# A change to a kernel

A Trainium2 kernel in raw Bass. Each change is traced through the code before it is run; then its result is given, and at the end why.

## The inputs

From the reference program:

~~~python
D_MODEL = 1024
BATCH = 1
SEQ = 512
DEPTH = 2
GRID_W = 64
CTX_LEN = 256
MIX_WIDTH = D_MODEL
NA_HEADS = 6
NA_HEAD_DIM = 64
NA_WIDTH = NA_HEADS * NA_HEAD_DIM
NA_WIN_H = 8
NA_WIN_W = 16
NA_QBLOCK = 16
NA_STRIP = NA_QBLOCK + NA_WIN_W
DIFF_HEADS = 4
DIFF_QK_DIM = 48
DIFF_V_DIM = 2 * DIFF_QK_DIM
DIFF_WIDTH = DIFF_HEADS * DIFF_V_DIM
DIFF_QBLOCK = 128
ROPE_BASE = 10000.0
CONV_WIDTH = MIX_WIDTH - NA_WIDTH - DIFF_WIDTH
CONV_TAPS = 31
COL_SPLITS = (NA_WIDTH, NA_WIDTH, DIFF_WIDTH, DIFF_WIDTH,
              NA_WIDTH, NA_WIDTH, DIFF_WIDTH, DIFF_WIDTH,
              CONV_WIDTH, CONV_WIDTH, CONV_WIDTH)
IN_COLS = 4 * NA_WIDTH + 4 * DIFF_WIDTH + 3 * CONV_WIDTH
EPS = 1e-6
NEG_INF = -1e30
CHUNK = 64
NORM_EPS = 1e-6
FFN_HALF = 0.5
D_FF = 2816
A_HEAD_DIM = 64
A_WIDTH = D_MODEL // 2
A_HEADS = A_WIDTH // A_HEAD_DIM
W_LORA = 64
A_LORA = 64
G_LORA = 128
GN_EPS = 64e-5
A_PROJ = 3 * A_WIDTH + W_LORA + A_LORA + G_LORA
B_WIDTH = D_MODEL // 2
B_BLOCKS = 8
def setup_inputs(seed=0):
    out = dict(first_inputs(seed))
    for name, value in second_inputs(seed + 1).items():
        if name != "x":
            out[name + "_2"] = value
    return out
def setup_inputs(seed=0):
    import zlib
    import numpy as np
    out = dict(_drawn_inputs(seed))
    spreads = {}
    factors = {'na_rpb': 8.0,
     'diff_lq1': 3.847,
     'diff_lk1': 3.18,
     'conv_b': 3.907,
     'conv_ln_b': 6.978,
     'l0_k_k_2': 34.151,
     'l0_k_a_2': 4.872,
     'l0_lnx_b_2': 5.23,
     'l0_gate_a_b_2': 8.0,
     'l0_gate_x_b_2': 8.0,
     'l0_ffn2_post_g_2': 3.397,
     'l1_ffn1_post_g_2': 3.596,
     'l1_ffn2_pre_g_2': 3.256,
     'l1_ffn2_post_g_2': 4.622,
     'l1_mix_post_g_2': 3.031}
    for name, (base, spread) in spreads.items():
        noise = np.random.default_rng([zlib.crc32(name.encode()), seed]).standard_normal(out[name].shape)
        drawn = base * np.exp(spread * noise) if base else spread * noise
        out[name] = __import__('jax').numpy.asarray(drawn.astype(out[name].dtype))
    for name, factor in factors.items():
        out[name] = (out[name] * factor).astype(out[name].dtype)
    return out
~~~

## The kernel

This version passes the check below. Parts that the changes do not touch are left out, as marked.

~~~python
import math
from contextlib import ExitStack
import numpy as np
import concourse.bass as bass
from concourse import mybir
P = 128
D = 1024
DT = D // P
T = 512
TC = 256
TA = T + TC
DEPTH = 2
# ... lines 13 to 16 left out
DF_HEADS, DF_QK = 4, 48
# ... lines 18 to 21 left out
PAD = TAPS // 2
# ... lines 23 to 27 left out
A_W = 512
RW_HEADS = 8
HD = 64
CH = 128
NCH = T // CH
LEVELS = [1, 2, 4, 8, 16, 32, 64]
SB_HEADS = 16
EPS = 1e-6
GN_EPS = 64e-5
# ... lines 37 to 43 left out
def column_table():
# ... lines 45 to 51 left out
        names += [(f + "_pre", 8), (f + "_post", 8)]
    names += [("mu", 14), ("w0", 4), ("a0", 4), ("k_k", 4), ("k_a", 4), ("r_k", 4), ("lnx_g", 4),
              ("lnx_b", 4), ("rconv_w", 16), ("rconv_b", 4), ("ga_b", 4), ("gx_b", 4), ("lam", 4)]
    at, out = 0, {}
    for name, n in names:
        out[name] = (at, n)
        at += n
    return out, at
# ... lines 60 to 66 stand in the diff
def weight_order():
    def groups(l, gs, ctx):
        for g in gs:
            for m in range(4 if g in (2, 6, 7) else 3):
                yield (f"w_in{l}", IN_PIECE[g][m], True)
    for l in range(DEPTH):
        if l == 0:
            for c in range(24):
                yield (f"w_mod{l}", c, False)
        yield from groups(l, NA_GROUPS, l == 0)
        yield from groups(l, LATE_GROUPS, l == 0)
        if l == 0:
            for c in range(24):
                yield ("w_mod1", c, False)
        for c in range(16):
            yield (f"w_out{l}", c, True)
    for name in ("l0_ffn1", "mix0", "l0_ffn2", "l1_ffn1", "mix1", "l1_ffn2"):
        if name == "mix0":
            for c in range(22):
                yield ("l0_w_in", c, True)
            for c in range(8):
                yield ("l0_w_out", c, True)
# ... lines 89 to 105 left out
class Engine:
    def __init__(self, sem):
        self.sem, self.count, self.items, self.reached = sem, 0, [], {}
    def wait(self, after):
        for tok in after:
            if tok is None:
                continue
            sem, value = tok
            if self.reached.get(id(sem), 0) < value:
                self.reached[id(sem)] = value
                self.items.append(lambda e, s=sem, v=value: e.wait_ge(s, v))
    def do(self, fn, after=(), signal=True):
        self.wait(after)
        if signal:
            self.count += 1
            self.items.append(lambda e: fn(e).then_inc(self.sem, 1))
            return (self.sem, self.count)
        self.items.append(fn)
        return None
# ... lines 125 to 127 left out
    def dma(self, out, in_, queue, after=()):
        self.wait(after)
        queue[1] += 16
        s = queue[0]
        self.items.append(lambda e: e.dma_start(out, in_).then_inc(s, 16))
        return (s, queue[1])
# ... lines 134 to 138 left out
        self.buffers, self.n, self.left = buffers, 0, [()] * len(buffers)
    def take(self):
        held = 0
        while self.left[self.n % len(self.buffers)] is None:
            self.n += 1
            held += 1
            assert held < len(self.buffers), "every buffer is held"
        i = self.n % len(self.buffers)
        self.n += 1
        free, self.left[i] = self.left[i], None
        return i, self.buffers[i], list(free)
    def leave(self, i, *tokens):
        self.left[i] = tokens
    def free(self):
        return self.left[self.n % len(self.buffers)] is not None
def build(nc, ins, out_dram, upto=None, probe_dram=None):
# ... lines 155 to 158 left out
    ADD, SUB, MUL, MAX, MIN = ALU.add, ALU.subtract, ALU.mult, ALU.max, ALU.min
    ctx = ExitStack()
    with ctx:
        def sb(name, shape, dtype=f32):
# ... lines 163 to 171 left out
        h_at = nc.sbuf_base
# ... lines 173 to 176 left out
        banks = Ring([pairs[i // 2][:, 512 * (i % 2):512 * (i % 2) + 512] for i in range(8)])
        pe, dve, act, pool, sp = (Engine(sem(n)) for n in ("s_pe", "s_dve", "s_act", "s_pool", "s_sp"))
        raws, splits = Ring(raw_sb), Ring(split_sb)
        raw_q = [[sem(f"s_raw{i}"), 0] for i in range(N_RAW)]
        const_q, par_q, x_q, out_q, gate_q, lora_q, level_q = (
            [sem(n), 0] for n in ("s_const", "s_par", "s_x", "s_out", "s_gate", "s_lora", "s_levels"))
        rpb_q = [[sem(f"s_rpb{i}"), 0] for i in range(2)]
        def C(name, rows=P):
            at, n = CONSTS[name]
            return const[0:rows, at:at + n]
        def col(name, i=0, n=1, rows=P, base=0):
            at = COLUMNS[name][0] + i
            return par[base:base + rows, at:at + n]
        ident, ones, head_ones = C("ident"), C("ones"), C("head_ones")
        class Area:
            made = 0
            def __init__(self, at=None, size=WORK):
                self.at = work_at if at is None else at
# ... lines 195 to 200 stand in the diff
                assert self.at <= self.end, (self.at - self.end) / 4
                return t[tuple(slice(None) for _ in range(len(shape) + 1))]
        def h_tensors():
            area = Area(h_at)
            return area.take(DT, TA, dtype=f32r), area.take(DT, TA, dtype=f32r)
        def fence():
            ends = [e.last for e in (pe, dve, act, pool)]
            for e in (dve, act, pool):
                e.wait(ends)
            return ends
        const_in = sp.dma(const[:, :], ins["const"], const_q)
        par_in = sp.dma(par[:, :], ins["par"], par_q)
        x_in = sp.dma(x_sb[:, :, :], ins["xt"], x_q)
        loaded = [const_in, par_in]
        for e in (dve, act, pool, pe):
            e.wait(loaded)
        order = list(weight_order())
        at = {"dma": 0, "split": 0, "use": 0}
        arriving, prepared = {}, {}
        def issue_loads():
            while at["dma"] < len(order) and raws.free():
                name, index, _ = order[at["dma"]]
                dram = ins[name][index]
# ... lines 224 to 226 left out
        def split_next():
# ... lines 228 to 232 left out
            else:
# ... lines 234 to 236 left out
                t_lo = tt(pool, lo[:, 0:w], raw[:, 0:w], hi[:, 0:w].bitcast(f32), SUB, after=[t_hi, tok] + free)
# ... lines 238 to 250 left out
        def mm(out, lhsT, rhs, first, last, after=(), signal=None):
            signal = last if signal is None else signal
            return pe.do(lambda e: e.matmul(out, lhsT, rhs, start=first, stop=last, skip_group_check=True),
                         after, signal)
        def mm3(out, w_hi, w_lo, z_hi, z_lo, first, last, after=(), signal=None):
# ... lines 256 to 262 left out
        def tt(e, out, a, b, op, after=()):
            return e.do(lambda g: g.tensor_tensor(out, a, b, op), after)
        def ts(e, out, a, s1, op0, s2=None, op1=None, after=()):
            if op1 is None:
                return e.do(lambda g: g.tensor_scalar(out, a, s1, None, op0), after)
            return e.do(lambda g: g.tensor_scalar(out, a, s1, s2, op0, op1), after)
        def stt(out, a, s, b, op0, op1, after=()):
            return dve.do(lambda g: g.scalar_tensor_tensor(out, a, s, b, op0, op1), after)
        def copy(e, out, a, after=()):
            if e is act:
                return act.do(lambda g: g.activation(out, a, ACT.Copy), after)
            return e.do(lambda g: g.tensor_copy(out, a), after)
        def fn(out, a, f, after=(), scale=1.0, bias=None, accum=None):
            kw = {}
            if bias is not None:
                kw["bias"] = bias
            if accum is not None:
                kw["accum_out"] = accum
            return act.do(lambda g: g.activation(out, a, f, scale=scale, **kw), after)
        def memset(e, out, v, after=()):
            return e.do(lambda g: g.memset(out, v), after)
        def recip(out, a, after=()):
            return dve.do(lambda g: g.reciprocal(out, a), after)
# ... lines 286 to 296 left out
        def mean_square(tiles, n, ring, after, rows=P):
# ... lines 298 to 305 left out
        def rstd_of(out, i, bank, t_mm, n, n_feat, after=(), rows=P, eps=0):
            eps_ap = const[0:rows, CONSTS["eps"][0] + eps:CONSTS["eps"][0] + eps + 1]
            t = fn(out, bank[0:rows, 0:n], ACT.Sqrt, after=[t_mm] + list(after), scale=1.0 / n_feat, bias=eps_ap)
            banks.leave(i, t)
            return recip(out, out, after=[t])
# ... lines 311 to 383 left out
        def split_into(hi, lo, src, after, e_hi=None, e_lo=None):
            t_hi = copy(e_hi or act, hi, src, after=after)
            return [t_hi, tt(e_lo or pool, lo, src, hi.bitcast(f32), SUB, after=[t_hi] + list(after))]
        def project_out(names_of, k_tiles, total, y, sq, after, add=False, last=True):
# ... lines 388 to 425 left out
        def transpose(out, in_, after=(), signal=False):
            k = in_.shape[0]
            return pe.do(lambda e: e.transpose(out, in_, ident[0:k, 0:k]), after, signal)
        def modulation(l, area, filler=None):
# ... lines 430 to 551 left out
        def late_stage(l, total, area, mix, h, h_ready, mod_area):
# ... lines 553 to 627 left out
            def fill(n):
                for _ in range(n):
                    next(taps, None)
# ... lines 631 to 682 left out
            for (c0, c1) in spans(total):
# ... lines 684 to 695 left out
                for m in range(2):
                    yy = y[:, m, at_:at_ + w]
                    t1 = stt(yy, yy, col(f"ln_g{l}", m), rs[:, 0:w], MUL, MUL, after=[t])
                    t1 = fn(yy, yy, ACT.Silu, after=[t1], bias=col(f"ln_b{l}", m))
                    tt(dve, mix[:, 7 + m, c0:c1], yy, mix[:, 7 + m, c0:c1], MUL, after=[t1])
        def first_layer(l, total, x_toks):
# ... lines 702 to 717 left out
            ends = fence()
            h_area = Area(h_at)
# ... lines 720 to 727 left out
            sq = Ring([area.take(T) for _ in range(2)])
# ... lines 729 to 737 left out
        def ffn(name, f, x_toks):
            ends = fence()
# ... lines 740 to 745 left out
            hi, lo = h
            ends = fence()
# ... lines 748 to 750 left out
            sq = Ring([area.take(T) for _ in range(2)])
            for half in range(2):
                gate = {}
                def consume(m, c0, c1, b, t):
# ... lines 755 to 759 left out
                    r, sg_t, t1 = gate.pop(j)
                    k, a_t, free = act_r.take()
# ... lines 762 to 764 left out
                    t_lo = tt(dve, a_lo[:, j, :], a_t, a_hi[:, j, :].bitcast(f32), SUB, after=[t_hi] + a_free)
# ... lines 766 to 769 left out
                sums = project_out(lambda m: [(name + f"_w_out{half}", 2 * m, FFN_K[0]),
                                              (name + f"_w_out{half}", 2 * m + 1, FFN_K[1])],
                                   [(a_hi[:, k, :], a_lo[:, k, :]) for k in range(n_half)], T, y, sq, [dve.last],
                                   add=(half == 1), last=(half == 1))
            return add_normed(T, lambda j, s: half_g[:, f, j:j + 1], y, sums, Area(mark))
        def even_mixer(x_toks):
            ends = fence()
            h, h_ready = norm(T, lambda j, s: col("l0_mix_pre", j), None, x_toks, ends, Area())
            fence()
            area = Area()
            pa = area.take(14, T + 1)
            mixed = area.take(8, T)
            z = memset(pool, pa[:, :, 0:1], 0.0)
            at_rw = area.at
            tmp = Ring([area.take(T) for _ in range(2)])
            def into_pa(base):
                def go(m, c0, c1, b, t):
                    i = base + m
                    t = copy(act, pa[:, i, 1:T + 1], b, after=[t])
                    r, d, free = tmp.take()
                    t1 = tt(pool, d, pa[:, i, 0:T], pa[:, i, 1:T + 1], SUB, after=[t, z] + free)
                    t2 = stt(pa[:, i, 1:T + 1], d, col("mu", i), pa[:, i, 1:T + 1], MUL, ADD, after=[t1])
                    tmp.leave(r, t2)
                    return t
                return go
            names = [("l0_w_in", c) for c in range(22)]
            project(names[:14], P, h, h_ready, T, into_pa(0))
# ... lines 797 to 806 stand in the diff
            t = fn(c8[:, 0:4], c8[:, 0:4], ACT.Exp, after=[t], scale=-1.0)
            t = fn(c8[:, 0:4], c8[:, 0:4], ACT.Ln, after=[t], bias=ones[:, 0:1])
# ... lines 809 to 921 stand in the diff
            k_area = pa[:, 4:8, 1:T + 1]
# ... lines 923 to 967 stand in the diff
                        b0 = 64 * g
                        t = mm(bank[:, n * P:(n + 1) * P], ar[b0:b0 + 64, 0, n, cs], b_t[b0:b0 + 64, n, cs],
                               True, True, after=free)
                    xs, xts = x_m[:, 4 * g:4 * g + 4, :], xt_m[:, 4 * g:4 * g + 4, :]
# ... lines 972 to 1065 stand in the diff
                banks.leave(i, t)
            ends = fence()
            return out_of_mixer("l0_w_out", mixed, ends, "l0_mix_post", Area(at_rw))
        def out_of_mixer(w_name, z, ends, gain, area):
            h_area = Area(h_at)
            z_hi, z_lo = h_area.take(8, T, dtype=f32r), h_area.take(8, T, dtype=f32r)
            y = h_area.take(DT, T)
            t_in = []
            for k in range(8):
                t_in += split_into(z_hi[:, k, :], z_lo[:, k, :], z[:, k, :], ends, e_lo=dve if k % 2 else pool)
            sq = Ring([area.take(T) for _ in range(2)])
            sums = project_out(lambda m: [(w_name, m, 8)], [(z_hi[:, k, :], z_lo[:, k, :]) for k in range(8)],
                               T, y, sq, t_in)
            return add_normed(T, lambda j, s: col(gain, j), y, sums, area)
        def stick_breaking(x_toks):
            ends = fence()
            h, h_ready = norm(T, lambda j, s: col("l1_mix_pre", j), None, x_toks, ends, Area())
            fence()
            area = Area()
# ... lines 1085 to 1087 left out
            project(names[:16], P, h, h_ready, T, lambda m, c0, c1, b, t:
                    ts(dve, qk[:, m, :], b, HD ** -0.5 if m < 8 else 1.0, MUL, after=[t]))
            project(names[16:], P, h, h_ready, T, to_tokens(v, P, T, vt))
            ready = [act.last, dve.last, pe.last]
            for e in (act, dve, pool):
                e.wait(ready)
# ... lines 1094 to 1101 left out
            def block(tiles, j):
                i, at_ = at_j[j]
# ... lines 1104 to 1108 left out
            def scores(h):
                b0, tile = 64 * (h % 2), h // 2
# ... lines 1111 to 1153 left out
            def values(h):
                i_a, at_t, t_at = heads.pop(h)
                b0 = 64 * (h % 2)
# ... lines 1157 to 1170 left out
            ends = fence()
# ... lines 1172 to 1184 left out
        sp.wait([done])
# ... lines 1186 to 1201 left out
def constants():
    f = np.float32
    out = np.zeros((P, N_CONST), f)
    def put(name, v):
        at, n = CONSTS[name]
        out[:v.shape[0], at:at + n] = v
# ... lines 1208 to 1212 left out
    half = 24
    for b in range(0, 96, half):
# ... lines 1215 to 1217 left out
    put("rot", rot)
    put("half", (np.arange(96) >= DF_QK).astype(f)[:, None])
    put("eps", np.tile(np.array([[EPS, GN_EPS]], f), (P, 1)))
    t = np.arange(T)
    inv = (f(10000.0) ** (-np.arange(0, 24, 2, dtype=f) / f(24))).astype(f)
    cs, sn = np.zeros((96, T), f), np.zeros((96, T), f)
    for q in range(2):
        for part, pos in ((0, t // GRID_W), (1, t % GRID_W)):
            ang = (pos.astype(f)[None, :] * inv[:, None]).astype(f)
            for hh in range(2):
                o = q * 48 + part * 24 + hh * 12
                cs[o:o + 12], sn[o:o + 12] = np.cos(ang), np.sin(ang)
    put("cos", cs)
    put("sin", sn)
    qc = GRID_W - 1 - np.arange(P) % GRID_W
    st = np.clip(qc - WIN_W // 2, 0, GRID_W - WIN_W)
    kc = np.arange(GRID_W)
    ok = (kc[None, :] >= st[:, None]) & (kc[None, :] < st[:, None] + WIN_W)
# ... lines 1236 to 1242 stand in the diff
    return out
def level_mask(n):
    i, j = np.arange(P)[:, None] // n, np.arange(P)[None, :] // n
    m = ((i % 2 == 1) & (j == i - 1)).astype(np.float32)
    return m, m.T
def lay_out(inp):
    f = np.float32
    I = {k: np.asarray(v) for k, v in inp.items()}
# ... lines 1251 to 1254 left out
    def put(name, v, rows=P):
        at, n = COLUMNS[name]
        par[:v.shape[0], at:at + n] = v
    def cols(v):
        return v.reshape(-1, P).T
    for l in range(DEPTH):
        put(f"b_mod{l}", cols(I["b_mod"][l]))
        put(f"g_pre{l}", cols(I["g_pre"][l]))
        put(f"g_post{l}", cols(I["g_post"][l]))
        put(f"subln{l}", I["diff_subln_g"][l][:, None])
        put(f"conv_w{l}", I["conv_w"][l].reshape(TAPS, 2, P).transpose(2, 1, 0).reshape(P, 2 * TAPS))
# ... lines 1266 to 1273 left out
        for g, at in IN_PIECE.items():
# ... lines 1275 to 1296 left out
        for half in range(2):
# ... lines 1298 to 1322 left out
    at = 0
# ... lines 1324 to 1328 left out
def kernel(**inputs):
# ... lines 1330 to 1333 left out
    ins = {n: nc.dram_tensor(f"in_{n}", a.shape, mybir.dt.float32, kind="ExternalInput").ap()
# ... lines 1335 to 1341 left out
~~~

## The check

Each version is built for the chip and then run in the instruction-level simulator with its race detector on. The run must end, and the outputs must be finite and agree with the reference within bounds. A version can fail by a data race, a semaphore race, a deadlock, NaN or inf, wrong values, a read of memory that it has not written, or a refusal by the build. The simulator fills memory that was never written with NaN and refuses most reads of bytes that still belong to an earlier tile.

## Change 1, to the kernel above

~~~diff
--- before.py
+++ after.py
@@ -60,7 +60,7 @@
 COLUMNS, N_COLUMNS = column_table()
 CONSTS, N_CONST = {}, 0
 for _name, _n in (("ident", 128), ("ones", 128), ("head_ones", 128), ("rot", 96), ("half", 1), ("eps", 2),
-                  ("cos", 512), ("sin", 512), ("na_mask", 64), ("upper", 256), ("lower", 128),
+                  ("cos", 512), ("sin", 512), ("na_mask", 64), ("upper", 256), ("pick", 128),
                   ("suffix", 128), ("minus", 128), ("turn", 128)):
     CONSTS[_name] = (N_CONST, _n)
     N_CONST += _n
@@ -195,6 +195,8 @@
                 self.end = (h_at + 4 * 2 * DT * TA) if at is not None and at < work_at else work_at + 4 * WORK
             def take(self, *shape, dtype=f32):
                 Area.made += 1
+                import traceback
+                if Area.made in (141,142,143): print(Area.made, shape, traceback.extract_stack()[-2].line, traceback.extract_stack()[-3].line)
                 t = nc.alloc_sbuf_tensor_at(f"area{Area.made}", [P, *shape], dtype, offset=self.at)
                 self.at += 4 * int(np.prod(shape))
                 self.at += -self.at % 32
@@ -797,10 +799,23 @@
             project(names[14:], P, h, h_ready, T,
                     lambda m, c0, c1, b, t: copy(act if m % 2 else dve, mixed[:, m, :], b, after=[t]))
             t_pa = [act.last, dve.last, pool.last]
+            ends = fence()
+            h_area = Area(h_at)
+            ar = h_area.take(2, 4, T)
+            b_t, k_t = h_area.take(4, T), h_area.take(4, T)
+            v_c = h_area.take(A_W)
+            lora = h_area.take(2, T)
+            state, state_mid = h_area.take(4, HD), h_area.take(4, HD)
+            gw = h_area.take(2, 4 * HD)
+            xc, a_t, u_t = (h_area.take(T) for _ in range(3))
+            w2, a2, g2 = lora[0:64, 0, :], lora[64:128, 0, :], lora[:, 1, :]
             area = Area(at_rw)
-            xc, a_t, u_t, tm = area.take(T), area.take(T), area.take(T), area.take(T)
-            gw = area.take(2, 4 * HD)
-            t_gw = sp.dma(gw.rearrange("p a b -> p (a b)"), ins["gate_w"], gate_q, after=t_pa)
+            glo = area.take(T)
+            tot = area.take(4, 3 * NCH)
+            levels = area.take(14, P)
+            tok_l = sp.dma(lora.rearrange("p a b -> p (a b)"), ins["lora"], lora_q, after=ends)
+            t_gw = sp.dma(gw.rearrange("p a b -> p (a b)"), ins["gate_w"], gate_q, after=ends)
+            tok_v = sp.dma(levels.rearrange("p a b -> p (a b)"), ins["levels"], level_q, after=ends)
             lam = col("lam", 0, 4)
             c8 = small[:, C8:C8 + 16]
             t = fn(c8[:, 0:4], lam, ACT.Abs)
@@ -809,113 +824,131 @@
             t1 = ts(dve, c8[:, 4:8], lam, -1.0, MUL, 0.0, MAX)
             t1 = tt(dve, c8[:, 8:12], c8[:, 0:4], c8[:, 4:8], ADD, after=[t, t1])
             t_c8 = ts(dve, c8[:, 12:16], c8[:, 8:12], -8.0, MUL, after=[t1])
+            def rglru(free):
+                tm = pa[:, 13, 1:T + 1]
+                t_end = list(free)
+                for p in range(4):
+                    xb, gb = mixed[:, p, :], mixed[:, 4 + p, :]
+                    t = ts(dve, xc, xb, col("rconv_w", 4 * p + 3), MUL, col("rconv_b", p), ADD, after=t_end)
+                    yield
+                    for k in range(3):
+                        s = 3 - k
+                        t = stt(xc[:, s:T], xb[:, 0:T - s], col("rconv_w", 4 * p + k), xc[:, s:T], MUL, ADD,
+                                after=[t])
+                        yield
+                    outs = []
+                    for g, bias in ((0, "ga_b"), (1, "gx_b")):
+                        i, bank, bfree = banks.take()
+                        for b0 in (0, 64):
+                            tg = mm(bank[b0:b0 + 64, :], gw[b0:b0 + 64, g, p * HD:(p + 1) * HD], xc[b0:b0 + 64],
+                                    True, True, after=[t, t_gw] + bfree)
+                        tg = fn(a_t if g == 0 else u_t, bank[:, :], ACT.Sigmoid, after=[tg] + t_end, bias=col(bias, p))
+                        banks.leave(i, tg)
+                        outs.append(tg)
+                    yield
+                    t1 = ts(dve, a_t, a_t, c8[:, 12 + p:13 + p], MUL, after=outs + [t_c8])
+                    t5 = tt(dve, u_t, u_t, xc, MUL, after=[outs[1]])
+                    t2 = fn(tm, a_t, ACT.Tanh, after=[t1] + t_end, scale=-1.0)
+                    t3 = fn(a_t, a_t, ACT.Exp, after=[t2])
+                    yield
+                    t4 = tt(dve, xb, a_t, a_t, MUL, after=[t3])
+                    yield
+                    t4 = stt(tm, xb, 1.0, tm, ADD, MUL, after=[t4, t2])
+                    t4 = fn(tm, tm, ACT.Sqrt, after=[t4])
+                    yield
+                    t5 = tt(dve, u_t, u_t, tm, MUL, after=[t4, t5])
+                    yield
+                    t5 = dve.do(lambda g_, o=xb, a=a_t, b=u_t: g_.tensor_tensor_scan(o, a, b, 0.0, MUL, ADD),
+                                [t5, t3])
+                    t6 = fn(tm, gb, ACT.Square, after=[t5])
+                    yield
+                    t6 = ts(dve, tm, tm, 0.044715, MUL, 1.0, ADD, after=[t6])
+                    yield
+                    t6 = tt(dve, tm, tm, gb, MUL, after=[t6])
+                    t6 = fn(tm, tm, ACT.Tanh, after=[t6], scale=math.sqrt(2.0 / math.pi))
+                    yield
+                    t6 = stt(tm, tm, 1.0, gb, ADD, MUL, after=[t6])
+                    yield
+                    t6 = stt(gb, tm, 0.5, xb, MUL, MUL, after=[t6])
+                    t_end = [t6]
+                    yield
+            chunk_at = area.at
+            lo, root = area.take(T), area.take(T)
+            wt, at_ = area.take(4, T), area.take(4, T)
+            start = area.take(NCH, CH + 1)
+            decays = [(area.take(NCH, CH + 1), area.take(NCH, CH + 1)) for _ in range(2)]
+            pick = C("pick")
+            t_start = memset(pool, start, 0.0)
+            t_start = memset(pool, start[:, :, 0:1], 1.0, after=[t_start])
+            t_zero = [memset(pool, d[:, :, 0:1], 0.0) for two in decays for d in two]
+            t_lo = [fn(lo[0:64], pa[0:64, 12, 1:T + 1], ACT.Tanh), copy(act, lo[64:128], pa[64:128, 12, 1:T + 1])]
+            t_glo = fn(glo, pa[:, 13, 1:T + 1], ACT.Sigmoid)
+            t_w, t_a, t_kk, t_sq = [], [], [], []
             for p in range(4):
-                xb = mixed[:, p, :]
-                t = ts(dve, xc, xb, col("rconv_w", 4 * p + 3), MUL, col("rconv_b", p), ADD,
-                       after=t_pa + [act.last, dve.last, pe.last])
-                for k in range(3):
-                    s = 3 - k
-                    t = stt(xc[:, s:T], xb[:, 0:T - s], col("rconv_w", 4 * p + k), xc[:, s:T], MUL, ADD, after=[t])
-                outs = []
-                for g, bias in ((0, "ga_b"), (1, "gx_b")):
-                    i, bank, free = banks.take()
-                    for b0 in (0, 64):
-                        tg = mm(bank[b0:b0 + 64, :], gw[b0:b0 + 64, g, p * HD:(p + 1) * HD], xc[b0:b0 + 64], True, True,
-                                after=[t, t_gw] + free)
-                    dst = a_t if g == 0 else u_t
-                    tg = fn(dst, bank[:, :], ACT.Sigmoid, after=[tg, dve.last], bias=col(bias, p))
-                    banks.leave(i, tg)
-                    outs.append(tg)
-                t1 = ts(dve, a_t, a_t, c8[:, 12 + p:13 + p], MUL, after=outs + [t_c8])
-                t2 = fn(tm, a_t, ACT.Tanh, after=[t1], scale=-1.0)
-                t3 = fn(a_t, a_t, ACT.Exp, after=[t2])
-                t4 = tt(dve, xb, a_t, a_t, MUL, after=[t3])
-                t4 = stt(tm, xb, 1.0, tm, ADD, MUL, after=[t4, t2])
-                t4 = fn(tm, tm, ACT.Sqrt, after=[t4])
-                t5 = tt(dve, u_t, u_t, xc, MUL, after=[outs[1]])
-                t5 = tt(dve, u_t, u_t, tm, MUL, after=[t4, t5])
-                t5 = dve.do(lambda g_, o=xb, a=a_t, b=u_t: g_.tensor_tensor_scan(o, a, b, 0.0, MUL, ADD),
-                            [t5, t3])
-                gb = mixed[:, 4 + p, :]
-                t6 = fn(tm, gb, ACT.Square, after=[t5])
-                t6 = ts(dve, tm, tm, 0.044715, MUL, 1.0, ADD, after=[t6])
-                t6 = tt(dve, tm, tm, gb, MUL, after=[t6])
-                t6 = fn(tm, tm, ACT.Tanh, after=[t6], scale=math.sqrt(2.0 / math.pi))
-                t6 = stt(tm, tm, 1.0, gb, ADD, MUL, after=[t6])
-                t6 = stt(gb, tm, 0.5, xb, MUL, MUL, after=[t6])
-            ends = fence()
-            h_area = Area(h_at)
-            ar = h_area.take(2, 4, T)
-            b_t, k_t = h_area.take(4, T), h_area.take(4, T)
-            v_all = h_area.take(NCH, A_W)
-            lora = h_area.take(2, T)
-            tok_l = sp.dma(lora.rearrange("p a b -> p (a b)"), ins["lora"], lora_q, after=ends)
-            w2, a2, g2 = lora[0:64, 0, :], lora[64:128, 0, :], lora[:, 1, :]
-            def v_tok(c, h):
-                return v_all[:, c, h * HD:(h + 1) * HD]
-            area = Area(at_rw)
-            glo = area.take(T)
-            tot = area.take(4, 2 * NCH)
-            levels = area.take(14, P)
-            tok_v = sp.dma(levels.rearrange("p a b -> p (a b)"), ins["levels"], level_q, after=ends)
-            chunk_at = area.at
-            lo = area.take(T)
-            sc = [area.take(T) for _ in range(4)]
-            pb = area.take(NCH, CH + 1)
-            ones_row = area.take(CH)
-            t = fn(lo[0:64], pa[0:64, 12, 1:T + 1], ACT.Tanh)
-            t = copy(act, lo[64:128], pa[64:128, 12, 1:T + 1])
-            t = fn(glo, pa[:, 13, 1:T + 1], ACT.Sigmoid)
-            t_one = memset(pool, ones_row, 1.0)
-            t_pb = memset(pool, pb[:, :, 0:1], 1.0)
-            ready = [t, t_one, t_pb]
+                i, bank, free = banks.take()
+                t = mm(bank[:, :], w2[:, p * P:(p + 1) * P], lo[0:64], True, True, after=free + [tok_l] + t_lo)
+                t_w.append(fn(wt[:, p, :], bank[:, :], ACT.Sigmoid, after=[t], bias=col("w0", p)))
+                banks.leave(i, t_w[p])
+                i, bank, free = banks.take()
+                t = mm(bank[:, :], a2[:, p * P:(p + 1) * P], lo[64:128], True, True, after=free)
+                t_a.append(fn(at_[:, p, :], bank[:, :], ACT.Sigmoid, after=[t], bias=col("a0", p)))
+                banks.leave(i, t_a[p])
+                t_kk.append(ts(dve, b_t[:, p, :], pa[:, 4 + p, 1:T + 1], col("k_k", p), MUL))
+                t_sq.append(fn(k_t[:, p, :], b_t[:, p, :], ACT.Square, after=[t_kk[p]]))
+            def per_head(src, after):
+                i, bank, free = banks.take()
+                for p in range(4):
+                    t = mm(bank[32 * p:32 * p + 32, :], head_ones[:, 48:80], src(p), True, True,
+                           after=free + [after[p]], signal=True)
+                return i, bank, t
+            def to_heads(v, p, after):
+                i, bank, free = banks.take()
+                return i, bank, mm(bank[:, :], pick[32 * p:32 * p + 32, :], v[32 * p:32 * p + 32], True, True,
+                                   after=free + after)
+            i, bank, t = per_head(lambda p: k_t[:, p, :], t_sq)
+            t = fn(root, bank[:, :], ACT.Sqrt, after=[t])
+            banks.leave(i, t)
+            t = ts(dve, root, root, 1e-12, MAX, after=[t])
+            t = recip(root, root, after=[t])
+            for p in range(4):
+                i, bank, t2 = to_heads(root, p, [t])
+                t_kk[p] = tt(dve, b_t[:, p, :], b_t[:, p, :], bank[:, :], MUL, after=[t2])
+                banks.leave(i, t_kk[p])
             def by_chunk(v):
                 return v.rearrange("p (c n) -> p c n", c=NCH)
-            t_first = None
+            def each_token(v):
+                return v.rearrange("p (c n) -> p c n", n=1).broadcast_to((P, NCH, CH + 1))
+            d_free = [[], []]
             for p in range(4):
                 r, k, v = (pa[:, 4 * q + p, 1:T + 1] for q in range(3))
-                wt, at_, kk, km = sc
-                i, bank, free = banks.take()
-                tm_ = mm(bank[:, :], w2[:, p * P:(p + 1) * P], lo[0:64], True, True, after=free + [tok_l] + ready)
-                t1 = fn(wt, bank[:, :], ACT.Sigmoid, after=[tm_, dve.last, pool.last], bias=col("w0", p))
-                banks.leave(i, t1)
-                i, bank, free = banks.take()
-                tm_ = mm(bank[:, :], a2[:, p * P:(p + 1) * P], lo[64:128], True, True, after=free)
-                t2 = fn(at_, bank[:, :], ACT.Sigmoid, after=[tm_], bias=col("a0", p))
-                banks.leave(i, t2)
-                t1 = fn(wt, wt, ACT.Exp, after=[t1], scale=-math.exp(-0.5))
-                t3 = ts(dve, kk, k, col("k_k", p), MUL, after=[t1, pe.last])
-                t4 = fn(km, kk, ACT.Square, after=[t3])
-                i, bank, free = banks.take()
-                t4 = mm(bank[:, :], head_ones, km, True, True, after=free + [t4])
-                t4 = fn(km, bank[:, :], ACT.Sqrt, after=[t4])
-                banks.leave(i, t4)
-                t4 = ts(dve, km, km, 1e-12, MAX, after=[t4])
-                t4 = recip(km, km, after=[t4])
-                t4 = tt(dve, kk, kk, km, MUL, after=[t4])
-                for c in range(NCH):
-                    t5 = dve.do(lambda g, c=c: g.tensor_tensor_scan(pb[:, c, 1:CH + 1], wt[:, c * CH:(c + 1) * CH],
-                                                                    ones_row, 1.0, MUL, MUL),
-                                [t1, t_one, t_pb] + ([t_first] if t_first else []))
-                t5 = copy(dve, tot[:, p, 0:NCH], pb[:, :, CH // 2], after=[t5])
-                t5 = recip(tot[:, p, NCH:2 * NCH], tot[:, p, 0:NCH], after=[t5])
-                for c in range(NCH):
-                    t6 = ts(dve, pb[:, c, :], pb[:, c, :], tot[:, p, NCH + c:NCH + c + 1], MUL, after=[t5])
-                t7 = copy(dve, tot[:, p, NCH:2 * NCH], pb[:, :, CH], after=[t6])
-                t8 = stt(by_chunk(ar[:, 0, p, :]), by_chunk(kk), -1.0, pb[:, :, 0:CH], MUL, MUL, after=[t4, t7])
-                t9 = tt(dve, by_chunk(ar[:, 1, p, :]), by_chunk(r), pb[:, :, 1:CH + 1], MUL, after=[t7])
-                t10 = recip(pb[:, :, 1:CH + 1], pb[:, :, 1:CH + 1], after=[t9, t8])
-                t11 = tt(dve, kk, kk, at_, MUL, after=[t8, t2])
-                t12 = tt(dve, by_chunk(b_t[:, p, :]), by_chunk(kk), pb[:, :, 1:CH + 1], MUL, after=[t10, t11])
-                t13 = ts(dve, at_, at_, -1.0, ADD, col("k_a", p), MUL, after=[t11])
-                t13 = stt(k, at_, 1.0, k, ADD, MUL, after=[t13, t3])
-                t14 = tt(dve, by_chunk(k_t[:, p, :]), by_chunk(k), pb[:, :, 1:CH + 1], MUL, after=[t10, t13])
-                t_first = memset(dve, pb[:, :, 0:1], 1.0, after=[t14])
+                dec, inv = decays[p % 2]
+                kk, a_p = b_t[:, p, :], at_[:, p, :]
+                td = []
+                for d, sign in ((dec, -1.0), (inv, 1.0)):
+                    t = fn(d[:, :, 1:CH + 1], by_chunk(wt[:, p, :]), ACT.Exp,
+                           after=[t_w[p]] + t_zero + d_free[p % 2], scale=sign * math.exp(-0.5))
+                    td.append(dve.do(lambda g, d=d: g.tensor_tensor_scan(
+                        d.rearrange("p c n -> p (c n)"), d.rearrange("p c n -> p (c n)"),
+                        start.rearrange("p c n -> p (c n)"), 0.0, MUL, ADD), [t, t_start]))
+                mid, end, inv_mid = (tot[:, p, n * NCH:(n + 1) * NCH] for n in range(3))
+                t1 = copy(dve, mid, dec[:, :, CH // 2], after=td)
+                t2 = copy(dve, inv_mid, inv[:, :, CH // 2], after=td)
+                t3 = tt(dve, dec, dec, each_token(inv_mid), MUL, after=[t1, t2])
+                t4 = tt(dve, inv, inv, each_token(mid), MUL, after=[t1, t2])
+                t5 = copy(dve, end, dec[:, :, CH], after=[t3])
+                t9 = tt(pool, by_chunk(ar[:, 1, p, :]), by_chunk(r), dec[:, :, 1:CH + 1], MUL, after=[t3])
+                t8 = stt(by_chunk(ar[:, 0, p, :]), by_chunk(kk), -1.0, dec[:, :, 0:CH], MUL, MUL, after=[t_kk[p], t3])
+                t11 = tt(pool, kk, kk, a_p, MUL, after=[t8, t_a[p]])
+                t12 = tt(pool, by_chunk(kk), by_chunk(kk), inv[:, :, 1:CH + 1], MUL, after=[t4, t11])
+                t13 = ts(dve, a_p, a_p, -1.0, ADD, col("k_a", p), MUL, after=[t11])
+                t13 = stt(k, a_p, 1.0, k, ADD, MUL, after=[t13])
+                t14 = tt(dve, by_chunk(k_t[:, p, :]), by_chunk(k), inv[:, :, 1:CH + 1], MUL, after=[t4, t13])
                 t15 = stt(r, r, col("r_k", p), k, MUL, MUL, after=[t13, t9])
                 i, bank, free = banks.take()
                 t15 = mm(bank[:, :], head_ones, r, True, True, after=free + [t15])
                 t15 = tt(dve, r, bank[:, :], v, MUL, after=[t15])
                 banks.leave(i, t15)
+                d_free[p % 2] = [t5, t9, t12, t14, t8]
             ends = fence()
             area = Area(chunk_at)
             x_m, xt_m, m_ab_t, m_ak_t, m_rb_t, m_rk_t, t1_m = (area.take(8, P) for _ in range(7))
@@ -923,45 +956,57 @@
             b_tok, k_tok = k_area[:, 0, :], k_area[:, 1, :]
             sa, rhs = k_area[:, 2, :], k_area[:, 3, :]
             m_off = Ring([area.take(4, P) for _ in range(2)])
-            state, state_mid = h_area.take(4, HD), h_area.take(4, HD)
             upper = C("upper").rearrange("p (a b) -> p a b", a=2)
-            lower = C("lower")
             for e in (dve, pool):
                 e.wait([tok_v])
             lv = lambda n, tr: levels[:, 2 * n + tr, :]
             t_s = memset(dve, state, 0.0)
+            beside = rglru(ends)
+            def fill(n=1):
+                for _ in range(n):
+                    next(beside, None)
+            def v_tok(h):
+                return v_c[:, h * HD:(h + 1) * HD]
             def slot_of(h):
                 return 4 * (h % 2) + h // 2
             def rep(m, n):
                 return m.rearrange("p (a b) -> p a b", a=1).broadcast_to((P, n, P))
+            def halves(v, n, odd):
+                return v.rearrange("p g (a t n) -> p g a t n", t=2, n=n)[:, :, :, odd, :]
+            def packed(bank, n):
+                return bank[:, 0:256].rearrange("p (g a n) -> p g a n", g=4, n=n)
             for c in range(NCH):
                 cs = slice(c * CH, (c + 1) * CH)
-                gate_c = [act.last, dve.last, pool.last, pe.last]
                 for e in (act, dve, pool):
-                    e.wait(gate_c)
-                for src, dst in ((lambda p: pa[:, 8 + p, 1 + c * CH:1 + (c + 1) * CH], None),
+                    e.wait([pe.last])
+                for src, dst in ((lambda p: pa[:, 8 + p, 1 + c * CH:1 + (c + 1) * CH], v_c),
                                  (lambda p: b_t[:, p, cs], b_tok), (lambda p: k_t[:, p, cs], k_tok)):
                     i, bank, free = banks.take()
                     for p in range(4):
                         t = transpose(bank[:, p * P:(p + 1) * P], src(p), after=free + ends, signal=(p == 3))
-                    t2 = copy(act, v_all[:, c, :] if dst is None else dst, bank[:, :], after=[t])
+                    t2 = copy(act, dst, bank[:, :], after=[t])
                     banks.leave(i, t2)
+                t_tok = t2
+                t_m = {}
+                def masked(left, m1, m2, half):
+                    for odd in range(2):
+                        i, bank, free = banks.take()
+                        b0 = 64 * odd
+                        for n in range(2):
+                            pair = 2 * half + n
+                            t = mm(bank[:, n * 256:(n + 1) * 256].rearrange("p (a b) -> p a b", a=2),
+                                   left[b0:b0 + 64, pair, cs], ar[b0:b0 + 64, :, pair, cs], True, True,
+                                   after=free + ends)
+                        v4 = bank[:, :].rearrange("p (n a b) -> p n a b", n=2, a=2)
+                        at4 = 4 * odd + 2 * half
+                        for a_, m in ((0, m1), (1, m2)):
+                            t2 = tt(dve, m[:, at4:at4 + 2, :], v4[:, :, a_, :], rep(upper[:, a_, :], 2), MUL,
+                                    after=[t])
+                        banks.leave(i, t2)
+                        t_m[odd] = t2
                 for half in range(2):
-                    for left, m1, m2 in ((b_t, m_ab_t, m_rb_t), (k_t, m_ak_t, m_rk_t)):
-                        for odd in range(2):
-                            i, bank, free = banks.take()
-                            b0 = 64 * odd
-                            for n in range(2):
-                                pair = 2 * half + n
-                                t = mm(bank[:, n * 256:(n + 1) * 256].rearrange("p (a b) -> p a b", a=2),
-                                       left[b0:b0 + 64, pair, cs], ar[b0:b0 + 64, :, pair, cs], True, True,
-                                       after=free + ends)
-                            v4 = bank[:, :].rearrange("p (n a b) -> p n a b", n=2, a=2)
-                            at4 = 4 * odd + 2 * half
-                            for a_, m in ((0, m1), (1, m2)):
-                                t2 = tt(dve, m[:, at4:at4 + 2, :], v4[:, :, a_, :], rep(upper[:, a_, :], 2), MUL,
-                                        after=[t])
-                            banks.leave(i, t2)
+                    masked(b_t, m_ab_t, m_rb_t, half)
+                t_xs = [None, None]
                 for g in range(2):
                     i, bank, free = banks.take()
                     for n in range(4):
@@ -972,94 +1017,109 @@
                     t = tt(dve, xs, bank[:, :].rearrange("p (n b) -> p n b", n=4), rep(lv(0, 0), 4), MUL, after=[t])
                     banks.leave(i, t)
                     t = tt(dve, xs, xs, rep(ident, 4), ADD, after=[t])
-                    t = tt(dve, xts, m_ab_t[:, 4 * g:4 * g + 4, :], rep(lv(0, 1), 4), MUL, after=[dve.last])
-                    t_x = tt(dve, xts, xts, rep(ident, 4), ADD, after=[t])
-                t_xs = [t_x, t_x]
+                    t = tt(dve, xts, m_ab_t[:, 4 * g:4 * g + 4, :], rep(lv(0, 1), 4), MUL, after=[t_m[g]])
+                    t_xs[g] = tt(dve, xts, xts, rep(ident, 4), ADD, after=[t])
+                for half in range(2):
+                    masked(k_t, m_ak_t, m_rk_t, half)
                 for n_l in range(1, 7):
+                    size = 2 ** n_l
+                    t_c = [None, None]
                     for g in range(2):
                         gs4 = slice(4 * g, 4 * g + 4)
                         r_, off, ofree = m_off.take()
-                        t_off = tt(pool, off, m_ab_t[:, gs4, :], rep(lv(n_l, 1), 4), MUL, after=[t_x] + ofree)
+                        t_off = tt(pool, off, m_ab_t[:, gs4, :], rep(lv(n_l, 1), 4), MUL, after=[t_m[g]] + ofree)
                         i, bank, free = banks.take()
                         for n in range(4):
                             t = mm(bank[:, n * P:(n + 1) * P], off[:, n, :], x_m[:, 4 * g + n, :], True, True,
                                    after=free + [t_off, t_xs[g]])
                         m_off.leave(r_, pe.last)
-                        tc1 = copy(act, t1_m[:, gs4, :], bank[:, :].rearrange("p (n b) -> p n b", n=4),
-                                   after=[t])
-                        banks.leave(i, tc1)
-                        outs = []
-                        i2, bank2, free2 = banks.take()
-                        for n in range(4):
-                            t = mm(bank2[:, n * P:(n + 1) * P], t1_m[:, 4 * g + n, :], xt_m[:, 4 * g + n, :], True, True,
-                                   after=free2 + [tc1])
+                        t_c[g] = copy(act, t1_m[:, gs4, :], bank[:, :].rearrange("p (n b) -> p n b", n=4), after=[t])
+                        banks.leave(i, t_c[g])
+                    for g in range(2):
+                        gs4 = slice(4 * g, 4 * g + 4)
+                        one = lambda n: slice(4 * g + n, 4 * g + n + 1)
                         if n_l < 6:
                             i3, bank3, free3 = banks.take()
                             for n in range(4):
-                                t3_ = mm(bank3[:, n * P:(n + 1) * P], xt_m[:, 4 * g + n, :], t1_m[:, 4 * g + n, :],
-                                         True, True, after=free3)
-                            t4_ = tt(dve, x_m[:, gs4, :], x_m[:, gs4, :],
-                                     bank3[:, :].rearrange("p (n b) -> p n b", n=4), ADD, after=[t3_, dve.last])
-                            banks.leave(i3, t4_)
-                        t_xs[g] = tt(dve, xt_m[:, gs4, :], xt_m[:, gs4, :],
-                                     bank2[:, :].rearrange("p (n b) -> p n b", n=4), ADD, after=[pe.last])
+                                t3 = mm(packed(bank3, size)[:, n], xt_m[:, 4 * g + n, :],
+                                        halves(t1_m[:, one(n), :], size, 0)[:, 0], True, True, after=free3 + [t_c[g]])
+                            xe = halves(x_m[:, gs4, :], size, 0)
+                            t3 = tt(dve, xe, xe, packed(bank3, size), ADD, after=[t3, t_xs[g]])
+                            banks.leave(i3, t3)
+                        i2, bank2, free2 = banks.take()
+                        for n in range(4):
+                            t = mm(packed(bank2, size)[:, n], t1_m[:, 4 * g + n, :],
+                                   halves(xt_m[:, one(n), :], size, 1)[:, 0], True, True, after=free2 + [t_c[g]])
+                        xo = halves(xt_m[:, gs4, :], size, 1)
+                        t_xs[g] = tt(dve, xo, xo, packed(bank2, size), ADD, after=[t, t_xs[g]])
                         banks.leave(i2, t_xs[g])
+                        fill()
                 for p in range(4):
                     t_sm = ts(dve, state_mid[:, p, :], state[:, p, :], tot[:, p, c:c + 1], MUL, after=[t_s])
+                t_r = []
                 for odd in range(2):
                     i, bank, free = banks.take()
                     b0 = 64 * odd
                     for n in range(4):
                         o = bank[:, n * HD:(n + 1) * HD]
                         mm(o, ar[b0:b0 + 64, 0, n, cs], state_mid[b0:b0 + 64, n, :], True, False,
-                           after=free + [t_sm, act.last])
-                        t = mm(o, m_ak_t[:, 4 * odd + n, :], v_tok(c, 2 * n + odd), False, True)
+                           after=free + [t_sm, t_tok, t_m[1]])
+                        t = mm(o, m_ak_t[:, 4 * odd + n, :], v_tok(2 * n + odd), False, True)
                     t = copy(act, rhs[:, 256 * odd:256 * odd + 256], bank[:, 0:256], after=[t])
+                    t_r.append(t)
                     banks.leave(i, t)
+                fill()
                 i, bank, free = banks.take()
                 for h in range(8):
                     t2 = mm(bank[:, h * HD:(h + 1) * HD], xt_m[:, h, :], rhs[:, h * HD:(h + 1) * HD], True, True,
-                            after=free + [t] + t_xs)
+                            after=free + t_r + t_xs)
                 t_sa = copy(act, sa, bank[:, :], after=[t2])
                 banks.leave(i, t_sa)
-                i, bank, free = banks.take()
-                for h in range(8):
-                    b0 = 64 * (h % 2)
-                    o = bank[b0:b0 + 64, (h // 2) * P:(h // 2 + 1) * P]
-                    mm(o, state_mid[b0:b0 + 64, h // 2, :], ar[b0:b0 + 64, 1, h // 2, cs], True, False,
-                       after=free + [t_sa])
-                    m_h = slot_of(h)
-                    mm(o, sa[:, m_h * HD:(m_h + 1) * HD], m_rb_t[:, m_h, :], False, False)
-                    t_y = mm(o, v_tok(c, h), m_rk_t[:, m_h, :], False, True)
                 i2, bank2, free2 = banks.take()
                 for h in range(8):
                     b0 = 64 * (h % 2)
                     o = bank2[b0:b0 + 64, (h // 2) * HD:(h // 2 + 1) * HD]
                     m_h = slot_of(h)
-                    mm(o, b_tok[:, h * HD:(h + 1) * HD], sa[:, m_h * HD:(m_h + 1) * HD], True, False, after=free2)
-                    t_n = mm(o, k_tok[:, h * HD:(h + 1) * HD], v_tok(c, h), False, True)
+                    mm(o, k_tok[:, h * HD:(h + 1) * HD], v_tok(h), True, False, after=free2)
+                    t_n = mm(o, b_tok[:, h * HD:(h + 1) * HD], sa[:, m_h * HD:(m_h + 1) * HD], False, True, after=[t_sa])
                 t_s = tt(dve, state, state_mid, bank2[:, 0:256].rearrange("p (a b) -> p a b", a=4), ADD, after=[t_n])
                 banks.leave(i2, t_s)
                 for p in range(4):
                     t_s2 = ts(dve, state[:, p, :], state[:, p, :], tot[:, p, NCH + c:NCH + c + 1], MUL, after=[t_s])
                 t_s = t_s2
-                y_c, sq_c = x_m[:, 0:4, :], x_m[:, 4:8, :]
-                t = copy(act, y_c, bank[:, :].rearrange("p (a b) -> p a b", a=4), after=[t_y, dve.last])
+                i, bank, free = banks.take()
+                for h in range(8):
+                    b0 = 64 * (h % 2)
+                    o = bank[b0:b0 + 64, (h // 2) * P:(h // 2 + 1) * P]
+                    mm(o, state_mid[b0:b0 + 64, h // 2, :], ar[b0:b0 + 64, 1, h // 2, cs], True, False, after=free)
+                    m_h = slot_of(h)
+                    mm(o, sa[:, m_h * HD:(m_h + 1) * HD], m_rb_t[:, m_h, :], False, False)
+                    t_y = mm(o, v_tok(h), m_rk_t[:, m_h, :], False, True)
+                t = copy(act, pa[:, 8:12, 1 + c * CH:1 + (c + 1) * CH], bank[:, :].rearrange("p (a b) -> p a b", a=4),
+                         after=[t_y])
                 banks.leave(i, t)
+            fill(100)
+            y_at = lambda p: pa[:, 8 + p, 1:T + 1]
+            ends = fence()
+            sq = [x_m[:, 0:4, :], x_m[:, 4:8, :], xt_m[:, 0:4, :], xt_m[:, 4:8, :]]
+            sq = [v.rearrange("p a b -> p (a b)") for v in sq]
+            root = t1_m[:, 0:4, :].rearrange("p a b -> p (a b)")
+            t_sq = []
+            for p in range(4):
                 i, bank, free = banks.take()
-                flat = lambda v: v.rearrange("p a b -> p (a b)")
-                t = mm(bank[:, :], head_ones, flat(y_c), True, True, after=free + [t])
-                t = stt(flat(y_c), bank[:, :], -1.0 / HD, flat(y_c), MUL, ADD, after=[t])
+                t = mm(bank[:, :], head_ones, y_at(p), True, True, after=free + ends)
+                t = stt(y_at(p), bank[:, :], -1.0 / HD, y_at(p), MUL, ADD, after=[t])
                 banks.leave(i, t)
-                t2 = fn(flat(sq_c), flat(y_c), ACT.Square, after=[t])
-                i, bank, free = banks.take()
-                t2 = mm(bank[:, :], head_ones, flat(sq_c), True, True, after=free + [t2])
-                t2 = rstd_of(flat(sq_c), i, bank, t2, 512, HD, eps=1)
-                tt(dve, mixed[:, 0:4, cs], y_c, sq_c, MUL, after=[t2])
+                t_sq.append(fn(sq[p], y_at(p), ACT.Square, after=[t]))
+            i, bank, t = per_head(lambda p: sq[p], t_sq)
+            t_rs = rstd_of(root, i, bank, t, T, HD, eps=1)
             for p in range(4):
                 m = mixed[:, p, :]
-                t = ts(dve, m, m, col("lnx_g", p), MUL, col("lnx_b", p), ADD, after=[dve.last])
-                t = tt(dve, m, m, pa[:, p, 1:T + 1], ADD, after=[t])
+                i, bank, t = to_heads(root, p, [t_rs])
+                t = tt(dve, m, bank[:, :], y_at(p), MUL, after=[t])
+                banks.leave(i, t)
+                t = ts(dve, m, m, col("lnx_g", p), MUL, col("lnx_b", p), ADD, after=[t])
+                t = tt(pool, m, m, pa[:, p, 1:T + 1], ADD, after=[t])
                 i, bank, free = banks.take()
                 t2 = mm(bank[:, :], g2[:, p * P:(p + 1) * P], glo, True, True, after=free)
                 t = tt(dve, m, bank[:, :], m, MUL, after=[t, t2])
@@ -1236,7 +1296,7 @@
     put("na_mask", np.where(ok, f(0), f(NEG)).astype(f))
     i, j = np.arange(P)[:, None], np.arange(P)[None, :]
     put("upper", np.concatenate([(i < j), (i <= j)], 1).astype(f))
-    put("lower", (j < i).astype(f))
+    put("pick", (i % 32 == 16 * (j // HD)).astype(f))
     put("suffix", -(i >= j).astype(f))
     put("turn", np.kron(np.eye(2), np.eye(GRID_W)[::-1]).astype(f))
     put("minus", -np.ones((P, P), f))
~~~

### Trace

1. The diff, hunk by hunk.
 - Constants: "lower" becomes "pick", both 128 columns.
 - `Area.take`: a `print` for areas 141 to 143.
 - Set-up: `ar`, `b_t`, `k_t`, `v_c`, `lora`, `state`, `state_mid`, `gw`, `xc`, `a_t`, `u_t` in the h area; `glo`, `tot` (3*NCH), `levels` at `at_rw`; three DMAs.
 - `rglru` becomes a generator with `tm` in `pa[:, 13]`.
 - Decay preparation: `wt`, `at_`, `start`, two pairs `decays`, `per_head`, `to_heads`, some work on pool.
 - Chunk loop: one `v_c`, a shorter opening wait, half-width level updates through `halves` and `packed`, `fill`, reordered state update, y kept in `pa[:, 8:12]`.
 - Tail: group norm over all 512 tokens.
 - `constants`: "pick" values.

2. Constants and print. `"lower"` is put and read only in the removed lines; `"pick"` has the same width, so no offset moves. The print touches no device memory. Closed.

3. Space in the h area, in words: `ar` 4096, `b_t` and `k_t` 4096, `v_c` 512, `lora` 1024, two states 512, `gw` 512, three tiles 1536. The sum is 12288, against `2 * DT * TA` = 2*8*768 = 12288. It fits exactly. In the work area the chunk phase grows by the 16 words of `tot`; the preparation phase needs 1024+4096+5*520 = 7720 words after `chunk_at`, below the chunk phase's 8192. WORK is in a left-out line; the growth is 64 bytes.

4. Are the DMAs early? `gw`, `lora` and `levels` wait on `ends = fence()`, which names pe, dve, act and pool; the projection's readers of h and the users of `tmp` are among them. Their readers wait on `t_gw`, `tok_l` and `tok_v`. Closed.

5. `per_head` and `to_heads`. `head_ones[:, 48:80]` has 16 columns of head 0 and 16 of head 1, so output row 32p+0 carries the first head of tile p and row 32p+16 the second. "pick" is 1 where `i % 32 == 16 * (j // HD)`, which selects exactly those rows. The four outputs start at 0, 32, 64, 96 and fill every quadrant of one bank, each with `start`. The Trainium skill's TensorE page gives 0/32/64/96 as the legal tile starts for rows and columns. In `to_heads`, K is 32 rows starting at 32p and the output is a fresh bank. Only one operand of the following `tt(dve, ...)` is PSUM. Closed.

6. Decay preparation, p = 0. `t_zero` sets column 0 of `dec` and `inv` to 0, and `start` is 1 at column 0 of each chunk and 0 elsewhere. The Exp fills `d[:, :, 1:CH + 1]`. The scan over 4*129 columns computes state = d*state + start. At column 0 the state becomes 0*previous + 1 = 1; afterwards it is the running product. Every chunk restarts at 1. Then `t3` multiplies all of `dec`, column 0 included, by `inv_mid`, and `t4` multiplies all of `inv` by `mid`. So column 0 of `dec` ends as `inv_mid` and column 0 of `inv` ends as `mid`. Right for p = 0; p = 1 uses the other pair, likewise right.

7. p = 2 takes `decays[0]` again. Does anything zero column 0 before the second scan? The Exp writes columns 1 to 128 only. `t_zero` is a list built once, before the loop; at p = 2 it is only waited on. `d_free` holds tokens of readers, not a memset. No printed line in the loop writes column 0 except the scan, `t3` and `t4`. So column 0 of `inv` at chunk c still holds p = 0's `mid`, and the restart becomes mid*previous + 1 in place of 1. Chunk 0 is saved by the initial 0.0. Chunks 1, 2 and 3 are not. p = 3 repeats this on `decays[1]`.

8. Size of the error. With a sigmoid near 0.5, one step of decay is about exp(-0.3). CH is 128, so `mid` is about e^-19 and the end of `inv` about e^38. At chunk 1 `inv` restarts at 1 + e^-19*e^38, about S = e^19; at chunk 2 about e^38, at chunk 3 about e^57. `inv` at the end of chunk 3 would be near e^95, above fp32's largest value of about e^88.7: inf. `dec` is barely disturbed (e^19*e^-38), but it is multiplied by the inflated `inv_mid`, so products of `ar` and `b_t` carry S squared: e^38 in chunk 1, e^76 in chunk 2.

9. Would a slow decay keep it finite? With products near 1, the restarts become about 2, 3 and 4, so the products in `m_ab_t` grow by 4 to 16. These feed the triangular inverse of a 128-wide block by doubling levels, `off @ x` then `x @ t1`, where entries compound through many powers. At a sigmoid of 0.1 S is already e^3.9 in chunk 1 and S squared reaches about e^23 in chunk 3; the compounded levels overflow fp32, and inf times a zero of a mask or an identity gives NaN. The decay weights are not printed, so only very slow decay could leave merely wrong finite values.

10. Other orders in the preparation. The Exp at p = 2 waits on `[t5, t9, t12, t14, t8]`, covering the dve and pool readers. `t11` follows `t8` and `t_a[p]`; `t13` follows `t11`; `t15` follows `t9`. The overwrite of `k_t` by `t14` comes after the PE read of the squares through the root chain. No race here.

11. `rglru` beside the loop. `xc` of the next p waits on `t_end = [t6]`, which follows the matmuls through `outs`, `t5` and the scan. `tm` is rewritten after `t_end`, and `glo` was read from `pa[:, 13]` before the fence. Each bank is left before a `yield`. There are fewer than 20 yields per p, and `fill(100)` exhausts the rest. Closed.

12. Chunk loop. act, dve and pool wait on `pe.last` at the top. Pool's reads of `m_ab_t` precede the PE matmuls that wait on `t_off`, so that wait also covers them. At n_l = 1 `packed` is [128, 4, 32, 2] and `halves` picks [128, 4, 32, 2]; at n_l = 6 it is [128, 4, 1, 64]. Even block columns of x and odd block columns of xt are those the level mask can change. The xt write waits on the last PE reader. The y copy into `pa[:, 8:12]` waits on `t_y`, after that chunk's transposes. Closed.

13. Tail. A fence precedes the reuse of `x_m`, `xt_m` and `t1_m`; `mixed[:, 0:4]` is free once `rglru` has ended. Closed.

14. Weighing. No race, hang or unwritten read appeared. The stale column 0 of the reused decay buffers is certain on every schedule. It inflates `inv` from chunk 1 of p = 2, and the inverse and chunk recurrence amplify it past fp32 range. The forecast is inf or NaN on the way, with finite wrong values as the second possibility.

Verdict before the run: it produces NaN or inf (chance of passing: 4 in 100).

### Result

The version produced NaN or inf.

~~~text
NonfiniteError: area142_190 has 21 nonfinite elements, 0.031795058139534885%
~~~

## Trying a fix

Step 7 found it: column 0 is cleared once for buffers used twice. The percentage makes area142_190 128*4*129 elements, the shape of `start` and `decays`, and `start` holds only 0 and 1. The repair tried here clears column 0 before every scan, in both buffers.

~~~diff
--- before.py
+++ after.py
@@ -881,5 +881,4 @@
             t_start = memset(pool, start, 0.0)
             t_start = memset(pool, start[:, :, 0:1], 1.0, after=[t_start])
-            t_zero = [memset(pool, d[:, :, 0:1], 0.0) for two in decays for d in two]
             t_lo = [fn(lo[0:64], pa[0:64, 12, 1:T + 1], ACT.Tanh), copy(act, lo[64:128], pa[64:128, 12, 1:T + 1])]
             t_glo = fn(glo, pa[:, 13, 1:T + 1], ACT.Sigmoid)
@@ -926,6 +925,7 @@
                 td = []
                 for d, sign in ((dec, -1.0), (inv, 1.0)):
+                    t_zero = memset(pool, d[:, :, 0:1], 0.0, after=d_free[p % 2])
                     t = fn(d[:, :, 1:CH + 1], by_chunk(wt[:, p, :]), ACT.Exp,
-                           after=[t_w[p]] + t_zero + d_free[p % 2], scale=sign * math.exp(-0.5))
+                           after=[t_w[p], t_zero] + d_free[p % 2], scale=sign * math.exp(-0.5))
                     td.append(dve.do(lambda g, d=d: g.tensor_tensor_scan(
                         d.rearrange("p c n -> p (c n)"), d.rearrange("p c n -> p (c n)"),
~~~

Each scan now starts all four chunks at 1. The memset waits on `d_free`, whose tokens follow the last writes and reads of both buffers; the scan follows it through the Exp. Products stay within exp(0.6065*128), about e^77.6, below fp32's limit. Pool gains a net four memsets, all waiting only on work of an earlier p, so no cycle arises. The remaining risk is a fault in the chunk loop or tail that the early stop hid. Chance of passing: 86 in 100.

The patched version passed the check.

The run confirms that clearing column 0 before every scan removes the fault; the patched version was not run on a chip. The patch cures it. It keeps the Exp behind a clear that touches other columns, and each clear from p = 1 on queues on pool behind `t12` of the previous p, so the Exp of each such p now also waits for pool's work on the previous p. Letting only the scan wait on `t_zero`, or clearing on dve after `d_free`, would be other places to mend.

## Why change 1 failed

The scan restarts a chunk only where its factor in column 0 is 0, since `start` adds the 1. The scan runs in place and leaves 1 in column 0, which `t3` and `t4` then scale with the whole buffers, so a reused buffer needs that column rewritten before its next scan. The rule comes from the code.

Before the change, each chunk had its own scan with initial value 1.0 into columns 1 to `CH`, and `t_first` set column 0 of `pb` back to 1.0 after `t14`, for every p. A chip would do the same arithmetic and be harmed; not run.

The trace in hindsight. The forecast before the first run was right, by the right cause: step 7 found the missing clear, and step 8's overflow of `inv` matches the shape of the reported tile. Which variable that tile is, and whether p = 2 or p = 3 overflowed, are not printed; `inv` is likely.

Step 9's growth "by 4 to 16" is too small: with products near 1, `dec` also restarts at about 2, 3 and 4, so `dec`, `inv_mid`, `inv` and `mid` all grow and their product rises by about 16 to 256. Step 14 puts the overflow in the inverse and the chunk recurrence, but the nonfinite values reported are in a decay buffer, which is filled before them, as in step 8.

Step 8 assumed a sigmoid near 0.5, since the decay weights are not printed. Step 9's "the compounded levels overflow fp32" was a guess; the result neither needs nor tests it. Step 3 left WORK unseen; the run got past the build. The run settles the doubt between inf and finite wrong values. The patched version passed, so the check showed no second fault behind the first.

To carry over. When loop iterations share alternating buffers, check that any part initialised once before the loop is still intact at every reuse, especially where a scan in place, or a whole-buffer scaling after it, changes the column that the scan relies on as its reset.
